# A change to a kernel

A Trainium2 kernel in Tile. Each change is traced through the code before it is run; then its result is given, and at the end why.

## The inputs

From the reference program:

~~~python
D_MODEL = 1024
BATCH = 1
SEQ = 1024
DEPTH = 1
RET_HEADS = 4
RET_DK = 256
RET_DV = 512
RET_CHUNK = 128
RET_QK_W = RET_HEADS * RET_DK
RET_V_W = RET_HEADS * RET_DV
ATT_GROUPS = ((128, 1), (512, 4), (2048, 16))
N_ATT_GROUPS = len(ATT_GROUPS)
ATT_HEADS_PER_GROUP = 4
ATT_HEAD_DIM = 128
ATT_GROUP_W = ATT_HEADS_PER_GROUP * ATT_HEAD_DIM
N_ATT_HEADS = N_ATT_GROUPS * ATT_HEADS_PER_GROUP
REL_BUCKETS = 32
REL_MAX_DIST = 2048
D_FF = 4 * D_MODEL
N_BRANCHES = 2
RMS_EPS = 1e-6
GN_EPS = 1e-5
ROPE_BASE = 10000.0
IN_SIZES = ([RET_QK_W, RET_QK_W, RET_V_W, RET_V_W]
            + [ATT_GROUP_W] * (3 * N_ATT_GROUPS)
            + [D_MODEL] * N_BRANCHES)
IN_COLS = sum(IN_SIZES)
IN_OFFSETS = [sum(IN_SIZES[:i + 1]) for i in range(len(IN_SIZES) - 1)]
kernel_name = "hybrid_retention_dilated_attn_block"
_drawn_inputs = setup_inputs
def setup_inputs(seed: int = 0) -> dict:
    key = jax.random.key(seed)
    ks = jax.random.split(key, 18)
    nrm = jax.random.normal
    f32 = jnp.float32
    return {
        "x": nrm(ks[0], (BATCH, SEQ, D_MODEL), f32),
        "c": nrm(ks[1], (BATCH, D_MODEL), f32),
        "w_ada": nrm(ks[2], (DEPTH, D_MODEL, 6 * D_MODEL), f32) * D_MODEL ** -0.5,
        "b_ada": nrm(ks[3], (DEPTH, 6 * D_MODEL), f32) * 0.02,
        "norm1_g": 1.0 + 0.02 * nrm(ks[4], (DEPTH, D_MODEL), f32),
        "w_in": nrm(ks[5], (DEPTH, D_MODEL, IN_COLS), f32) * D_MODEL ** -0.5,
        "rel_bias": nrm(ks[6], (REL_BUCKETS, N_ATT_HEADS), f32) * 0.5,
        "ret_gn_g": 1.0 + 0.02 * nrm(ks[7], (DEPTH, RET_V_W), f32),
        "ret_gn_b": 0.02 * nrm(ks[8], (DEPTH, RET_V_W), f32),
        "w_ret_out": nrm(ks[9], (DEPTH, RET_V_W, D_MODEL), f32) * RET_V_W ** -0.5,
        "w_att_out": nrm(ks[10], (DEPTH, ATT_GROUP_W, D_MODEL), f32) * ATT_GROUP_W ** -0.5,
        "w_o": nrm(ks[11], (DEPTH, D_MODEL, D_MODEL), f32) * D_MODEL ** -0.5,
        "norm2_g": 1.0 + 0.02 * nrm(ks[12], (DEPTH, D_MODEL), f32),
        "w_ff1": nrm(ks[13], (DEPTH, D_MODEL, D_FF), f32) * D_MODEL ** -0.5,
        "w_ff2": nrm(ks[14], (DEPTH, D_FF, D_MODEL), f32) * D_FF ** -0.5,
        "norm_f_g": 1.0 + 0.02 * nrm(ks[15], (D_MODEL,), f32),
    }
def setup_inputs(seed=0):
    import zlib
    import numpy as np
    out = dict(_drawn_inputs(seed))
    spreads = {}
    factors = {'norm1_g': 5.291,
     'ret_gn_g': 21.418,
     'ret_gn_b': 21.525,
     'norm2_g': 13.749,
     'norm_f_g': 21.063,
     'rel_bias': 14.762}
    for name, (base, spread) in spreads.items():
        noise = np.random.default_rng([zlib.crc32(name.encode()), seed]).standard_normal(out[name].shape)
        drawn = base * np.exp(spread * noise) if base else spread * noise
        out[name] = __import__('jax').numpy.asarray(drawn.astype(out[name].dtype))
    for name, factor in factors.items():
        out[name] = (out[name] * factor).astype(out[name].dtype)
    return out
~~~

## The kernel

This version passes the check below. Parts that the changes do not touch are left out, as marked.

~~~python
import math
from contextlib import ExitStack
import numpy as np
import concourse.bass as bass
import concourse.tile as tile
from concourse import mybir
from concourse._compat import with_exitstack
F32 = mybir.dt.float32
F32R = mybir.dt.float32r
AF = mybir.ActivationFunctionType
ALU = mybir.AluOpType
AX = mybir.AxisListType
P = 128
D = 1024
S = 1024
NK = D // P
H = 4
C = 128
NC = S // C
DV = 512
DFF = 4096
NEG = -1e30
RMS_EPS = 1e-6
# ... lines 24 to 37 left out
VC_BADA = 24
VC_GNG = 72
VC_GNB = 88
VC_W = 104
class Steps:
# ... lines 43 to 46 left out
    def mark(self):
        self.gate = sum(len(loads) for loads, _, _ in self.steps)
    def add(self, body, loads=(), manual=False):
        self.steps.append((list(loads), body, manual))
    def run(self, pre):
        nc = self.nc
        flat = [ld for loads, _, _ in self.steps for ld in loads]
        raws = {}
        state = {"issued": 0, "used": 0, "hold": len(flat)}
        def issue(hold=None):
            state["hold"] = hold or state["hold"]
            while state["issued"] < min(state["hold"], state["used"] + self.depth):
                i = state["issued"]
                raw = self.pool.tile([P, 1024], F32, tag="raw", name=f"raw{i}")
                src = flat[i][0]
                nc.sync.dma_start(raw if len(src.shape) == 2 else raw.rearrange("p (a b) -> p a b", a=src.shape[1]), src)
                raws[i] = raw
                state["issued"] += 1
        results = [[] for _ in self.steps]
        def weights_of(s):
            return sum(getattr(p, "weight", False) for _, p in self.steps[s][0])
        def prepare(s, room, only=False):
            if s >= len(self.steps):
                return
            loads = self.steps[s][0]
            while len(results[s]) < len(loads):
                prep = loads[len(results[s])][1]
                if getattr(prep, "weight", False):
                    if room == 0:
                        return
                    room -= 1
                elif only:
                    return
                if state["used"] not in raws:
                    return
                results[s].append(prep(raws.pop(state["used"])))
                state["used"] += 1
                issue()
        pre(issue, lambda room: prepare(0, room), self.gate, len(flat))
        for s, (loads, body, manual) in enumerate(self.steps):
            prepare(s, len(loads))
            mine = weights_of(s)
            args = [r for r in results[s] if r is not None]
            if manual:
                body(lambda room=3 - mine: prepare(s + 1, room), *args)
            else:
                room = 3 - max(mine, 1)
                for t in (s + 1, s + 2):
                    if t < len(self.steps) and room > 0:
                        done = sum(getattr(p, "weight", False) for _, p in self.steps[t][0][:len(results[t])])
                        prepare(t, room - done, t == s + 2)
# ... lines 98 to 102 left out
def block_kernel(ctx, tc, io, stop=None, dbg=None):
    nc = tc.nc
    ctx.enter_context(tc.manual_schedule())
    def fv(t):
        return t.bitcast(F32)
    dram = ctx.enter_context(tc.tile_pool(name="dram", bufs=1, space=bass.MemoryType.DRAM))
    cst = ctx.enter_context(tc.tile_pool(name="cst", bufs=1))
    wraw = ctx.enter_context(tc.tile_pool(name="wraw", bufs=3))
    whl = ctx.enter_context(tc.tile_pool(name="whl", bufs=3))
    ps_ctx = ExitStack()
    PS = {"p": ps_ctx.enter_context(tc.tile_pool(name="psum", bufs=2, space=bass.MemoryType.PSUM))}
    def ps_mm(name):
        return PS["p"].tile([P, 2, 512], F32, tag="mm", bufs=2, name=name)
    def ps_s(name, shape=(P, 512)):
        return PS["p"].tile(list(shape), F32, tag="s", bufs=PS.get("n", 4), name=name)
    def single_banks():
        ps_ctx.close()
        PS["p"] = ctx.enter_context(tc.tile_pool(name="psum1", bufs=8, space=bass.MemoryType.PSUM, reuse_waits="tile"))
        PS["n"] = 8
    vec = cst.tile([P, VC_W], F32, name="vec")
    ct = cst.tile([P, CS_W], F32, name="ct")
    mods = cst.tile([P, 48], F32, name="mods")
    a1 = cst.tile([P, NK], F32, name="a1")
    a2 = cst.tile([P, NK], F32, name="a2")
    dsh = cst.tile([P, NK // 2], F32, name="dsh")
    ident = ct[:, CS_ID:CS_ID + P]
    ones = ct[:, CS_ONE:CS_ONE + 1]
    mhalf = ct[:, CS_MH:CS_MH + 8]
    SH1, SC1, G1, SH2, SC2, G2 = (8 * i for i in range(6))
    steps = Steps(nc, wraw, 3)
    def split_w(raw):
        hi = whl.tile([P, 1024], F32R, tag="wh", name=raw.name + "h")
        lo = whl.tile([P, 1024], F32R, tag="wl", name=raw.name + "l")
        nc.scalar.copy(hi, raw)
        nc.vector.tensor_sub(lo, raw, fv(hi))
        return hi, lo
    split_w.weight = True
    def mm3(outs, w, xs, first, last, skip=False):
        wh, wl = w
        for o, (xh, xl) in zip(outs, xs):
            nc.tensor.matmul(o, wl, xh, start=first, stop=False, skip_group_check=skip)
        for o, (xh, xl) in zip(outs, xs):
            nc.tensor.matmul(o, wh, xl, start=False, stop=False, skip_group_check=skip)
        for o, (xh, xl) in zip(outs, xs):
            nc.tensor.matmul(o, wh, xh, start=False, stop=last, skip_group_check=skip)
    def wk(w, k):
        return w[0][:, k * P:(k + 1) * P], w[1][:, k * P:(k + 1) * P]
    r0 = ExitStack()
    right0 = r0.enter_context(tc.tile_pool(name="right0", bufs=1, side="right"))
    cb = right0.tile([P, 1024], F32, name="cb")
    hpool_ctx = ExitStack()
    hpool = hpool_ctx.enter_context(tc.tile_pool(name="hpool", bufs=1))
    hh = [hpool.tile([P, S], F32R, name=f"hh{k}") for k in range(NK)]
    hl = [hpool.tile([P, S], F32R, name=f"hl{k}") for k in range(NK)]
    def halves(h, l):
        return [(h[:, :512], l[:, :512]), (h[:, 512:], l[:, 512:])]
    hx = [halves(hh[k], hl[k]) for k in range(NK)]
    decay = right0.tile([P, H * C], F32, name="decay")
    cs = right0.tile([P, 2, S], F32, name="cossin")
    st_ctx = ExitStack()
    spool = st_ctx.enter_context(tc.tile_pool(name="spool", bufs=1))
    xt = [spool.tile([P, S], F32, name=f"xt{k}") for k in range(NK)]
# ... lines 165 to 177 stand in the diff
        for b in range(nb):
# ... lines 179 to 186 stand in the diff
        rb = ps_s(name + "rb")
        for b in range(nb):
# ... lines 189 to 272 stand in the diff
                                           accum_out=mods[:, i:i + 1])
            nc.vector.tensor_add(mods[:, i:i + 1], mods[:, i:i + 1], vec[:, VC_BADA + i:VC_BADA + i + 1])
        return prep
    def mod_load(i):
# ... lines 277 to 284 stand in the diff
        ts = slice(0, S) if j is None else slice(512 * j, 512 * j + 512)
        t = xt[k][:, ts]
        nc.vector.scalar_tensor_tensor(t, t, a1[:, k:k + 1], rb1 if j is None else first["rb"][j],
                                       op0=ALU.mult, op1=ALU.mult)
        nc.scalar.activation(hh[k][:, ts], t, AF.Identity, bias=mods[:, SH1 + k:SH1 + k + 1])
    def h1_low(k):
        nc.vector.scalar_tensor_tensor(hl[k], xt[k], mods[:, SH1 + k:SH1 + k + 1], fv(hh[k]),
                                       op0=ALU.add, op1=ALU.subtract)
    def proj_mm(ps, w, ks=range(NK)):
        outs = ps if isinstance(ps, list) else [ps[:, 0, :], ps[:, 1, :]]
        for k in ks:
            mm3(outs, wk(w, k), hx[k], k == 0, k == NK - 1)
    def proj_gen(ps, w):
        for k in range(NK):
            proj_mm(ps, w, [k])
            yield
    def at(gen, n, call):
        for i, _ in enumerate(gen):
            if i == n:
                call()
            yield
    def drain(gen):
        for _ in gen:
            pass
    def weave(main, n, fill, m, lag=0, rest=True):
        done = 0
        for i, _ in enumerate(main):
            while i >= lag and done * (n - lag) < (i + 1 - lag) * m:
                next(fill, None)
                done += 1
        if rest:
            drain(fill)
    ret_ctx = ExitStack()
    R = {}
    def open_ret():
        st_ctx.close()
        R["p"] = ret_ctx.enter_context(tc.tile_pool(name="ret", bufs=1, reuse_waits="tile"))
        R["state"] = R["p"].tile([P, 2, DV], F32, name="state")
        R["sh"] = R["p"].tile([P, 2, DV], F32R, name="stateh")
        R["sl"] = R["p"].tile([P, 2, DV], F32R, name="statel")
    def etile(name, dt=F32):
        return R["p"].tile([P, 1024], dt, tag="E", bufs=8, name=name)
    def vtile(name, dt=F32):
        return R["p"].tile([P, 1024], dt, tag="V", bufs=8, name=name)
    u_d = [dram.tile([P, S], F32, name=f"u{i}") for i in range(16)]
    hd = {}
    def new_head(h):
        hd.clear()
        hd["qk"] = R["p"].tile([P, 4, S], F32, tag="qk", name=f"qk{h}")
    def flat(ps):
        return ps.rearrange("p a b -> p (a b)")
    def rot1(h, i, ps, t=slice(0, S)):
        qk = hd["qk"]
        v = flat(ps) if t == slice(0, S) else ps
        nc.vector.tensor_mul(qk[:, 2 * i, t], v, cs[:, 0, t])
        nc.vector.tensor_mul(qk[:, 2 * i + 1, t], v, cs[:, 1, t])
    def rot2(h, i, ps):
# ... lines 342 to 347 left out
    def wv_prep(raw):
        hi, lo = etile(raw.name + "vh", F32R), etile(raw.name + "vl", F32R)
        nc.scalar.copy(hi, raw)
        nc.vector.tensor_sub(lo, raw, fv(hi))
        return hi, lo
    def jit_qk(h, c):
# ... lines 354 to 356 left out
        nc.scalar.copy(t[:, 0], src)
        nc.gpsimd.tensor_sub(t[:, 1], src, fv(t[:, 0]))
        hd["j", c] = t
    def s_kt(h, c):
        p = R["p"]
        t = hd["j", c]
        ps = ps_s(f"sT{h}{c}")
# ... lines 364 to 368 left out
        pk = ps_s(f"kT{h}{c}", (P, 2, P)) if c < NC - 1 else None
# ... lines 370 to 375 left out
        nc.scalar.copy(sm, ps[:, :C])
        nc.vector.tensor_add(sm, sm, ps[:, C:2 * C])
        nc.vector.tensor_mul(sm, sm, decay[:, h * C:(h + 1) * C])
        nc.scalar.copy(smh, sm)
        nc.vector.tensor_sub(sml, sm, fv(smh))
        hd["s", c] = (smh, sml)
        if pk is not None:
# ... lines 383 to 386 left out
            nc.vector.scalar_tensor_tensor(flat(kl), flat(pk), kd, fv(flat(kh)), op0=ALU.mult, op1=ALU.subtract)
            hd["k", c] = (kh, kl)
    def v_mm(ps, wv, c):
        tok = slice(c * C, (c + 1) * C)
        for k in range(NK):
            w = wv[k // 2]
            ws = slice((k % 2) * 512, (k % 2) * 512 + 512)
# ... lines 394 to 396 left out
    def v_proj(h, wv):
        p = R["p"]
        vh, vl = [], []
        for c in range(0, NC, 2):
# ... lines 401 to 404 left out
        for c in range(NC):
            ps = ps_s(f"v{h}{c}")
            v_mm(ps, wv, c)
            nc.scalar.copy(vh[c], ps)
            nc.vector.tensor_sub(vl[c], ps, fv(vh[c]))
# ... lines 410 to 413 left out
        hd["on"] = [etile(f"on{h}{e}") for e in range(4)]
    def on_T(h, c):
        po = ps_s(f"oT{h}{c}", (P, 4, P))
        on = hd["o", c]
        for e in range(4):
            nc.tensor.transpose(po[:, e, :], on[:, e * P:(e + 1) * P], ident)
        for e in range(4):
            nc.scalar.copy(hd["on"][e][:, c * C:(c + 1) * C], po[:, e, :])
    def u_final(h):
        for e in range(4):
            i = h * 4 + e
            t = hd["on"][e]
            nc.scalar.activation(t, t, AF.Identity, scale=vec[:, VC_GNG + i:VC_GNG + i + 1],
                                 bias=vec[:, VC_GNB + i:VC_GNB + i + 1])
            (nc.gpsimd if e % 2 == 0 else nc.vector).tensor_mul(t, t, hd["srg"][e])
            nc.sync.dma_start(u_d[i], t)
    def chunk(h, c, ahead, w=None):
# ... lines 431 to 435 left out
            hd["rgp"] = ps_mm(f"rg{h}{c}")
        ks = range(4 * (c % 2), 4 * (c % 2) + 4)
        vh, vl = hd["v"][c]
        st, sh, sl = R["state"], R["sh"], R["sl"]
        kvs = []
        if c < NC - 1:
            kh, kl = hd["k", c]
            for i in range(2):
                kv = ps_s(f"kv{h}{c}{i}")
                mm3([kv], (kh[:, i, :], kl[:, i, :]), [(vh, vl)], True, True)
                kvs.append(kv)
        proj_mm(hd["rgp"], hd["rgw"], ks[:2])
        for i, kv in enumerate(kvs):
            if c == 0:
                nc.vector.tensor_copy(st[:, i, :], kv)
            else:
                nc.vector.scalar_tensor_tensor(st[:, i, :], st[:, i, :], float(GAMMA[h] ** C), kv,
                                               op0=ALU.mult, op1=ALU.add)
        ahead(2)
        if c < NC - 1:
            s_kt(h, c + 1)
        po = ps_s(f"o{h}{c}")
        if c > 0:
            t = hd["j", c]
            for i in range(2):
                mm3([po], (t[:, 0, i, :], t[:, 1, i, :]), [(sh[:, i, :], sl[:, i, :])], i == 0, False)
        mm3([po], hd["s", c], [(vh, vl)], c == 0, True)
        if c < NC - 1:
            for i in range(2):
                nc.scalar.copy(sh[:, i, :], st[:, i, :])
                nc.vector.tensor_sub(sl[:, i, :], st[:, i, :], fv(sh[:, i, :]))
        if c + 2 < NC:
            jit_qk(h, c + 2)
        if c > 0:
            on_T(h, c - 1)
        proj_mm(hd["rgp"], hd["rgw"], ks[2:])
        bn = p.tile([P, 6], F32, tag="bn", bufs=2, name=f"bn{h}{c}")
        ba = p.tile([P, 2], F32, tag="ba", bufs=2, name=f"ba{h}{c}")
        gr = p.tile([P, 1], F32, tag="gr", bufs=2, name=f"gr{h}{c}")
        nc.vector.bn_stats(bn, po)
        nc.vector.bn_aggr(ba, bn)
        nc.vector.tensor_scalar(gr, ba[:, 1:2], ct[:, CS_QD2 + h:CS_QD2 + h + 1], GN_EPS, op0=ALU.mult, op1=ALU.add)
        nc.gpsimd.tensor_tensor(gr, gr, mhalf[:, 0:1], op=ALU.pow)
        nc.vector.tensor_mul(gr, gr, ct[:, CS_QD + h:CS_QD + h + 1])
        on = p.tile([P, DV], F32, tag="on", bufs=1, name=f"onm{h}{c}")
        nc.vector.tensor_scalar(on, po, ba[:, 0:1], gr, op0=ALU.subtract, op1=ALU.mult)
        hd["o", c] = on
        if c % 2 == 1:
            nc.scalar.activation(hd["srg"][c // 2], flat(hd["rgp"]), AF.Silu)
    def head_tail(h):
        on_T(h, NC - 1)
        u_final(h)
    def wsplit(ap):
        return ap, split_w
    def step_first(ahead, w0, w1):
        ps0, ps1 = ps_mm("q0"), ps_mm("q1")
        ps2 = []
# ... lines 493 to 500 stand in the diff
                h1_mods(k + 1)
                h1_scale(k + 1)
# ... lines 503 to 511 stand in the diff
                for n, (w, x) in enumerate(((wh, xh), (wh, xl), (wl, xh))):
                    for j in range(2):
                        nc.tensor.matmul(ps0[:, j, :], w[:, :P], x[:, 512 * j:512 * j + 512], start=n == 0, stop=False)
            elif k < NK - 2:
# ... lines 516 to 524 stand in the diff
            if k == 4:
# ... lines 526 to 532 stand in the diff
        first["ps"] = ps0, ps1, ps2
    def early_split(raw):
        hi = whl.tile([P, 1024], F32R, tag="wh", name=raw.name + "h")
# ... lines 536 to 542 stand in the diff
        open_ret()
        new_head(0)
        rot1(0, 0, first["ps"][0])
        rot2(0, 0, first["ps"][1])
        for j, ps in enumerate(first["ps"][2]):
            rot1(0, 1, ps, slice(512 * j, 512 * j + 512))
    steps.add(step_first, [(io["w_rq"][0], early_split), (io["w_rq"][1], early_split)], manual=True)
    steps.add(step_third, [(io["w_rk"][0], early_split)])
    def qk_step(h, which, i):
        def body(w):
            ps = ps_mm(f"qkp{h}{which}{i}")
            if which == 0 and i == 0:
                proj_mm(ps, w, range(0, 4))
                on_T(h - 1, NC - 1)
                proj_mm(ps, w, range(4, 8))
                u_final(h - 1)
                new_head(h)
            else:
                proj_mm(ps, w)
            (rot1, rot2)[i](h, which, ps)
        return body
    later_mods = [G1 + k for k in range(NK)] + [SH2 + k for k in range(NK)] + \
                 [SC2 + k for k in range(NK)] + [G2 + k for k in range(NK)]
    def run_v(h):
        def body(*ws):
            v_proj(h, ws)
        return body
    va_d = [dram.tile([S, 512], F32, name=f"vad{g}") for g in range(3)]
    def att_v(g):
        def body(*ws):
            for c in range(NC):
                ps = ps_s(f"av{g}{c}")
                v_mm(ps, ws, c)
                if c % 2 == 0:
                    t = vtile(f"av{g}{c}")
                o = t[:, DV * (c % 2):DV * (c % 2) + DV]
                nc.scalar.copy(o, ps)
                nc.sync.dma_start(va_d[g][c * C:(c + 1) * C], o)
        return body
    for h in range(H):
        for which in range(2):
            if h > 0 and which == 1:
                steps.add(att_v(h - 1), [(io["w_av"][4 * (h - 1) + j], wv_prep) for j in range(4)])
            for i in range(2):
                if h == 0 and (which, i) != (1, 1):
                    continue
                src = io["w_rq"] if which == 0 else io["w_rk"]
                steps.add(qk_step(h, which, i), [wsplit(src[2 * h + i])])
        steps.add(run_v(h), [(io["w_rv"][4 * h + j], wv_prep) for j in range(4)])
        for c in range(NC):
            steps.add((lambda h, c: lambda ahead, *w: chunk(h, c, ahead, *w))(h, c),
                      ([wsplit(io["w_rg"][4 * h + c // 2])] if c % 2 == 0 else []) + [mod_load(later_mods[8 * h + c])],
                      manual=True)
    A = {}
    att_ctx = ExitStack()
    right_ctx = ExitStack()
    def open_att():
        ret_ctx.close()
# ... lines 601 to 613 left out
    def tok(g, blk):
        return slice(128 * blk, 128 * blk + 128)
    def keys(g, blk):
        if g == 0 and blk > 0 or g == 1 and blk % 2 == 1:
            return slice(128 * (blk - 1), 128 * (blk + 1))
# ... lines 619 to 657 left out
    def att_q(pair, g, a, w, ps, is_q):
        t = "q" if is_q else "k"
        hi, lo = ring(f"{t}h{pair}{g}{a}"), ring(f"{t}l{pair}{g}{a}")
        src, h_, l_ = by_blocks(ps, g), shaped(hi, g), shaped(lo, g)
        if is_q:
            nc.scalar.mul(h_, src, QSCALE)
            nc.vector.scalar_tensor_tensor(l_, src, QSCALE, fv(h_), op0=ALU.mult, op1=ALU.subtract)
        else:
            nc.scalar.copy(h_, src)
            nc.vector.tensor_sub(l_, src, fv(h_))
        A[t, g, a] = (hi, lo)
    def scores_gen(pair, g, a):
# ... lines 670 to 673 left out
        for bank in SB[g]:
            ps = ps_s(f"sc{pair}{g}{a}{bank[0]}")
            col = 0
            cols = []
            for blk in bank:
# ... lines 679 to 681 left out
                cols.append((col, n))
                col += n
            n = cols[0][1]
            if all(x[1] == n for x in cols):
# ... lines 686 to 693 left out
                nb = len(bank)
                nc.vector.tensor_add(out, ps[:, :col].rearrange("p (b x) -> p b x", b=nb),
                                     bias_of(g, a, n == 256)[:, None, :].to_broadcast([P, nb, n]))
# ... lines 697 to 700 left out
    def scores_end(pair, g, a):
# ... lines 702 to 714 left out
        for blk in range(8):
            v = pslice(g, t, blk)[0]
            nc.scalar.activation(v, v, AF.Exp, bias=ng[:, blk:blk + 1], accum_out=st[:, g, blk, 2 + a:3 + a])
# ... lines 718 to 726 left out
    def v_prep(pair, g, j):
        def prep(raw):
# ... lines 729 to 732 left out
            nc.scalar.copy(hi, raw)
            nc.vector.tensor_sub(lo, raw, fv(hi))
# ... lines 735 to 798 left out
    def pv_tr(pair, g, a, bank):
        p, t = A["p"], A["P", g, a]
        pt = ps_s(f"pt{pair}{g}{a}{bank[0]}")
# ... lines 802 to 806 left out
        nc.scalar.copy(ph[:, :n], pt[:, :n])
        nc.vector.tensor_sub(pl[:, :n], pt[:, :n], fv(ph[:, :n]))
        return ph, pl
    def pv_mm(g, a, bank, pt, acc, seen):
        ph, pl = pt
        runs = []
        for i, (q, half, k) in enumerate(bank):
            if runs and runs[-1][2] == k and q == runs[-1][1] + runs[-1][3] and q % 4 != 0:
                runs[-1][3] += 1
            else:
                runs.append([i, q, k, 1])
        for i, q, k, n in runs:
            cs = slice(i * 128, (i + n) * 128)
# ... lines 820 to 822 left out
            first = bk not in seen
            seen.add(bk)
            nc.tensor.matmul(o, v[1], ph[:, cs], start=first, stop=False, skip_group_check=True)
            nc.tensor.matmul(o, v[0], pl[:, cs], start=False, stop=False, skip_group_check=True)
            nc.tensor.matmul(o, v[0], ph[:, cs], start=False, stop=True, skip_group_check=True)
    def pv_end(pair, g, a, acc):
        f = flat(acc)
        sumt = A["P", 0, a][:, :1024]
        if g == 0:
            nc.scalar.copy(sumt, f)
# ... lines 833 to 836 left out
        if g == 2:
# ... lines 838 to 840 left out
            nc.scalar.copy(ah, sumt)
            nc.vector.tensor_sub(al, sumt, fv(ah))
            A["att", h] = (ah, al)
    def pv(pair, *groups):
# ... lines 845 to 859 left out
        for item in items:
            queue.append((*item, pv_tr(pair, *item)))
            yield item is items[2]
            if len(queue) == 3:
                yield mm(*queue.pop(0))
# ... lines 865 to 878 left out
    def att_step(pair, i, is_q):
        g, a = combos[i]
        def body(*args):
# ... lines 882 to 884 left out
            if i == 0 and pair == 0 and is_q:
                for _ in range(4):
                    next(gen)
                on_T(H - 1, NC - 1)
# ... lines 889 to 938 left out
    for pair in range(2):
        for i, (g, a) in enumerate(combos):
            for is_q, src in ((True, io["w_aq"]), (False, io["w_ak"])):
                more = v_loads(0, 1 if is_q else 2) if i == 0 and pair == 1 else []
                steps.add(att_step(pair, i, is_q), [wsplit(src[g * 4 + 2 * pair + a])] + more,
                          manual=i == 0 and pair == 1)
        for n in range(4):
            steps.add(cover_step(pair, n), [wsplit(io["w_gate"][4 * pair + n])] + (v_loads(pair, 0) if n == 3 else []))
# ... lines 947 to 949 left out
    def gate_step(b, i):
        def body(*args):
            w = args[-1]
            ps = ps_mm(f"gate{b}{i}")
            if i == 0:
                weave_pv(at(proj_gen(ps, w), 5, args[0]), NK - 1, 1, 1, 2)
                att_ctx.close()
                G["p"] = gate_ctx.enter_context(
                    tc.tile_pool(name="gates", bufs=1, side="right", reuse_waits="tile"))
# ... lines 959 to 969 left out
    for i in range(8):
        steps.add(gate_step(1, i), [wsplit(io["w_gate"][8 + i])] + (v_loads(1, 1) + v_loads(1, 2) if i == 0 else []),
                  manual=i == 0)
    def open_mh():
        hpool_ctx.close()
        G["mh"] = mh_ctx.enter_context(tc.tile_pool(name="mh", bufs=1, reuse_waits="tile"))
        nc.vector.scalar_tensor_tensor(a2, mods[:, SC2:SC2 + NK], 1.0, vec[:, VC_N2:VC_N2 + NK],
                                       op0=ALU.add, op1=ALU.mult)
        G["mp"] = mh_ctx.enter_context(tc.tile_pool(name="mp", bufs=1, reuse_waits="tile"))
        sh = mods[:, SH2:SH2 + NK].rearrange("p (m j) -> p m j", j=2)
        nc.vector.tensor_sub(dsh, sh[:, :, 0], sh[:, :, 1])
    def mh(name):
        return G["mh"].tile([P, 512], F32R, tag="mh", bufs=32, name=name)
    def u_prep(h, e):
        def prep(raw):
            if h % 2 == 0:
                r = []
                for j in range(2):
                    s = raw[:, 512 * j:512 * j + 512]
                    hi, lo = mh(f"uh{h}{e}{j}"), mh(f"ul{h}{e}{j}")
                    nc.scalar.copy(hi, s)
                    nc.vector.tensor_sub(lo, s, fv(hi))
                    r.append((hi, lo))
            else:
                hi = A["r1"].tile([P, S], F32R, tag="att", bufs=8, name=f"uh{h}{e}")
                lo = A["r1"].tile([P, S], F32R, tag="att", bufs=8, name=f"ul{h}{e}")
                nc.scalar.copy(hi, raw)
                nc.vector.tensor_sub(lo, raw, fv(hi))
# ... lines 998 to 1012 left out
    def ret_out_step(h, j):
        def body(w):
            xs = [G["u", h, e] for e in range(4)]
            for f in range(2):
# ... lines 1017 to 1023 left out
                if h == H - 1:
                    r = []
                    for hf in range(2):
                        s = m[:, 512 * hf:512 * hf + 512]
                        hi, lo = mh(f"mh{i}{hf}"), mh(f"ml{i}{hf}")
                        nc.scalar.copy(hi, s)
                        nc.vector.tensor_sub(lo, s, fv(hi))
                        r.append((hi, lo))
# ... lines 1032 to 1037 left out
    for j in range(4):
        steps.add(att_out_step(j), [wsplit(io["w_att_out"][j])] + behind)
        behind = [(u_d[j], u_prep(0, j))]
    for h in range(H):
        for j in range(4):
            steps.add(ret_out_step(h, j), [wsplit(io["w_ret_out"][4 * h + j])] + behind)
            behind = [(u_d[4 * (h + 1) + j], u_prep(h + 1, j))] if h + 1 < H else []
    def x1_load(f, src=None):
        t = G["p"].tile([P, S], F32, tag="g0", bufs=8, name=f"x1{'r' if src else ''}_{f}")
        nc.sync.dma_start(t, (src or io["xT"])[f])
        G["x1", f] = t
    def norm_acc(x, f, key, pool):
        n = x.shape[1]
        if f == 0:
            acc = pool.tile([P, 512], F32, tag="nacc", bufs=2, name=f"acc{key}")[:, :n]
            nc.scalar.activation(acc, x, AF.Square)
            G["acc", key] = acc
        else:
            sq = pool.tile([P, 512], F32, tag="nsq", bufs=2, name=f"sq{key}{f}")[:, :n]
            nc.scalar.activation(sq, x, AF.Square)
            (nc.vector if f == 7 else nc.gpsimd).tensor_add(G["acc", key], G["acc", key], sq)
    def wo_step(hf, f):
        def body(w):
# ... lines 1061 to 1069 left out
            hs = slice(512 * hf, 512 * hf + 512)
            ps = ps_s(f"wo{hf}{f}")
            for k in range(NK):
                mm3([ps], wk(w, k), [G["m", k][hf]], k == 0, k == NK - 1)
            if hf == 1 and f == 0:
                G["rs"] = rstd_rows(G["acc", "n20"], "n20", G["mp"])
            if hf == 1 and f == 1:
                G["rb"] = rstd_bcast(G["rs"], 0, 4, "n20")
# ... lines 1078 to 1080 left out
            nc.vector.scalar_tensor_tensor(x, ps, mods[:, G1 + f:G1 + f + 1], x, op0=ALU.mult, op1=ALU.add)
# ... lines 1082 to 1089 left out
    def h2_first(ks):
        def low():
            k, t, lo, hi = G.pop("h2low")
            nc.vector.scalar_tensor_tensor(lo, t, mods[:, SH2 + k:SH2 + k + 1], fv(hi), op0=ALU.add, op1=ALU.subtract)
        for k in ks:
            t = G["x1", k][:, :512]
            nc.vector.scalar_tensor_tensor(t, t, a2[:, k:k + 1], G["rb"], op0=ALU.mult, op1=ALU.mult)
            hi, lo = mh(f"h2h{k}"), mh(f"h2l{k}")
            nc.scalar.activation(hi, t, AF.Identity, bias=mods[:, SH2 + k:SH2 + k + 1])
# ... lines 1099 to 1104 left out
    for hf in range(2):
        for f in range(8):
            steps.add(wo_step(hf, f), [wsplit(io["w_o"][f])])
# ... lines 1108 to 1115 left out
    def w1_load(q, part):
        if q < 2:
            t = G["p"].tile([P, 1024], F32, tag="g1", bufs=8, name=f"w1r{q}{part}")
        elif q < 3:
            t = wraw.tile([P, 1024], F32, tag="raw", name=f"w1r{q}{part}")
        else:
            t = G["p"].tile([P, 1024], F32, tag="g0", bufs=8, name=f"w1r{q}{part}")
        nc.sync.dma_start(t, io["w_ff1"][2 * q + part - 1])
        W1[q, part] = t
    def wprep(*items):
        for q, n in items:
# ... lines 1127 to 1136 left out
            tag = wslots.pop(0)
# ... lines 1138 to 1143 left out
            nc.scalar.copy(t[:, :512], src)
            nc.vector.tensor_sub(t[:, 512:], src, fv(t[:, :512]))
            W1[q, n] = t, tag
    def product(q, n, ms=range(4)):
        bank = BANK[n]
        M.setdefault(("ps", q), [None] * 4)
        if M["ps", q][bank] is None:
            M["ps", q][bank] = ps_s(f"f1{q}{bank}")
# ... lines 1152 to 1156 left out
        if ms[-1] == 3 and tag in ("att", "wh", "wl"):
            wslots.append(tag)
    def relu2(q, n, src):
# ... lines 1160 to 1168 left out
        nc.scalar.activation(o, o, AF.Square)
        if n in ("12", "21"):
            nc.sync.dma_start(a_d[2 * q + i], M["out", q][i])
    def post(q, n):
        a, d, b, c = M["ps", q]
        if n == "11":
            M["u", q] = G["mp"].tile([P, 512], F32, tag="nsq", bufs=2, name=f"u{q}")
            nc.scalar.copy(M["u", q], a)
# ... lines 1177 to 1187 left out
    def x_split(name, m, src, pool, tag, bufs, k=None):
# ... lines 1189 to 1194 left out
        if k is None:
            nc.scalar.copy(hi, src)
            return lambda: nc.vector.tensor_sub(lo, src, fv(hi))
        sh = mods[:, SH2 + k:SH2 + k + 1]
        nc.scalar.activation(hi, src, AF.Identity, bias=sh)
        return lambda: nc.vector.scalar_tensor_tensor(lo, src, sh, fv(hi), op0=ALU.add, op1=ALU.subtract)
    def ff1(ahead):
        def t_(k, half):
            return G["x1", k][:, 512 * half:512 * half + 512]
        def norm(k):
            t = t_(k, 1)
            nc.vector.scalar_tensor_tensor(t, t, a2[:, k:k + 1], G["rb"], op0=ALU.mult, op1=ALU.mult)
        single_banks()
        product(0, "11", range(3))
        G["rs"] = rstd_rows(G["acc", "n21"], "n21", G["mp"], lambda: wprep((2, "11"), (2, "s1")))
# ... lines 1210 to 1212 left out
        G["rb"] = rstd_bcast(G["rs"], 0, 4, "n21")
# ... lines 1214 to 1230 left out
        lows = []
        for m in range(4):
            if m > 0:
                norm(2 * m + 1)
            lows.append(x_split("22", m, t_(2 * m + 1, 1), None, "mh", 32, 2 * m + 1))
            t3 = t_(2 * m, 1)
            nc.vector.scalar_tensor_tensor(t3, t3, dsh[:, m:m + 1], t_(2 * m + 1, 1), op0=ALU.add, op1=ALU.subtract)
# ... lines 1238 to 1240 left out
        def t2(m):
            k = 2 * m + 1
            t = t_(k, 1)
            lows[m]()
            nc.vector.scalar_tensor_tensor(t, t, mods[:, SH2 + k:SH2 + k + 1], t_(2 * m, 0), op0=ALU.add, op1=ALU.add)
# ... lines 1246 to 1256 left out
        def t4(m):
            k = 2 * m + 1
            t = t_(k, 0)
            nc.vector.scalar_tensor_tensor(t, t, mods[:, SH2 + k:SH2 + k + 1], t_(k, 1), op0=ALU.add, op1=ALU.subtract)
# ... lines 1261 to 1281 left out
        for i, (q, n) in enumerate(items):
            if q == NQ - 2 and n == "s4":
                first["release all"]()
# ... lines 1285 to 1292 left out
            while sums and len(wslots) > 1:
                wprep(sums.pop(0))
            post(q, n)
            if q == NQ - 1 and n == "12":
                ahead()
        x1_load(6, x1_d)
        x1_load(7, x1_d)
    def a_prep(t):
        def prep(raw):
# ... lines 1302 to 1304 left out
            nc.scalar.copy(hi, raw)
            nc.vector.tensor_sub(lo, raw, fv(hi))
            M["a", t] = (hi, lo)
        return prep
    def ff2(c, j):
        def body(w):
            xs = [halves(*M["a", 4 * c + k]) for k in range(4)]
            for f in range(2):
                i = 2 * j + f
                ps = [ps_s(f"f2{c}{i}{hf}") for hf in range(2)]
                k4_mm(ps, w, f, xs)
                for hf in range(2):
                    x = G["x1", i][:, 512 * hf:512 * hf + 512]
                    nc.vector.scalar_tensor_tensor(x, ps[hf], mods[:, G2 + i:G2 + i + 1], x, op0=ALU.mult, op1=ALU.add)
# ... lines 1319 to 1321 left out
    def last_prep(j):
        def prep(raw):
            for f in range(2):
                src = raw[:, 512 * f:512 * f + 512]
                hi, lo = mh(f"wlh{j}{f}"), mh(f"wll{j}{f}")
                nc.scalar.copy(hi, src)
                nc.vector.tensor_sub(lo, src, fv(hi))
                WL[2 * j + f] = (hi, lo)
        return prep
    def ff2_last(r, j):
        t0, n = RUNS[r]
        hs = slice(t0, t0 + n)
        def body():
            for i in (2 * j, 2 * j + 1):
                ps = ps_s(f"f2l{r}{i}")[:, :n]
# ... lines 1337 to 1340 left out
                nc.vector.scalar_tensor_tensor(x, ps, mods[:, G2 + i:G2 + i + 1], x, op0=ALU.mult, op1=ALU.add)
# ... lines 1342 to 1359 left out
    def fin_rows(r):
        G["rs", r] = rstd_rows(G["acc", f"nf{r}"], f"nf{r}", G["mp"])
    def fin_bcast(r):
        G["rb", r] = rstd_bcast(G["rs", r], 0, RUNS[r][1] // P, f"nf{r}")
    def fin_out(r, tiles):
        t0, n = RUNS[r]
        hs = slice(t0, t0 + n)
        for i in tiles:
# ... lines 1368 to 1370 left out
            nc.vector.scalar_tensor_tensor(o[:, i % 2, :], G["x1", i][:, hs], vec[:, VC_NF + i:VC_NF + i + 1],
                                           G["rb", r], op0=ALU.mult, op1=ALU.mult)
            if i % 2 == 1:
                nc.sync.dma_start(io["out"][i - 1:i + 1].rearrange("f p t -> p f t")[:, :, hs], o)
# ... lines 1375 to 1382 left out
    steps.add(ff1, manual=True)
    behind = [(a_d[t], a_prep(t)) for t in range(4)]
    for c in range(7):
        for j in range(4):
            steps.add(ff2(c, j), [wsplit(io["w_ff2"][4 * c + j])] + behind)
            behind = [(a_d[4 * c + 4 + j], a_prep(4 * c + 4 + j))]
    for r in range(3):
        for j in range(4):
            steps.add(ff2_last(r, j), behind + [(io["w_ff2"][28 + j], last_prep(j))] if r == 0 else [])
# ... lines 1392 to 1395 left out
    right_ctx.close()
def _cols(w):
    k, n = w.shape
    return np.ascontiguousarray(w.reshape(k // P, P, n // P, P).transpose(2, 1, 0, 3)).reshape(n // P, P, -1)
def _pairs(w):
    k, n = w.shape
    t = w.reshape(k // 256, 2, P, n // 256, 2, P).transpose(3, 4, 2, 1, 0, 5)
    return np.ascontiguousarray(t).reshape(n // P, P, -1)
def _k4(w):
    k = w.shape[0]
    t = w.reshape(k // 512, 4, P, 4, 2, P).transpose(0, 3, 2, 4, 1, 5)
    return np.ascontiguousarray(t).reshape(k // 512 * 4, P, 1024)
def _vcols(w, width):
    n = w.shape[1] // width
    kk = 1024 // width
    t = w.reshape(NK // kk, kk, P, n, width).transpose(3, 0, 2, 1, 4)
    return np.ascontiguousarray(t).reshape(n * (NK // kk), P, 1024)
def _vec(v):
    return np.asarray(v).reshape(-1, P).T
def _constants():
    f = np.float32
    half = 128
    inv = (f(10000.0) ** (-np.arange(half, dtype=f) / f(half))).astype(f)
    ang = inv[:, None] * np.arange(S, dtype=f)[None, :]
    cossin = np.stack([np.cos(ang), np.sin(ang)], axis=1).astype(f)
    cst = np.zeros((P, CS_W), f)
    decay = np.zeros((P, H * C), f)
    cst[:, CS_ID:CS_ID + P] = np.eye(P, dtype=f)
    i = np.arange(C, dtype=np.float64)
    for h in range(H):
        lg = math.log(GAMMA[h])
        decay[:, h * C:(h + 1) * C] = \
            np.where(i[None, :] >= i[:, None], np.exp(-lg * (i[:, None] + 1)), 0.0) / 16.0
        cst[:, CS_KDEC + h] = np.exp(lg * (C - 1 - i)) / 16.0
        cst[:, CS_QD + h] = np.exp(lg * (i + 1))
        cst[:, CS_QD2 + h] = np.exp(2 * lg * (i + 1))
    cst[:, CS_ONE] = 1.0
    cst[:, CS_MH:CS_MH + 8] = -0.5
    def bucket(d):
        large = 16 + (np.log(np.maximum(d, 1).astype(f) / f(16)) / f(math.log(2048 / 16)) * f(16)).astype(np.int32)
        return np.where(d < 16, d, np.minimum(large, 31))
    onehot = np.zeros((33, 3, 384), f)
    y = np.arange(384)
    m = 255 - y
    for g, (win, dil) in enumerate(GROUPS):
        if g < 2:
            ok, dist = (m >= 0) & (m <= 128), np.clip(m, 0, 128) * dil
        else:
            ok, dist = (m >= 0) & (m <= 127) & (m % 2 == 0), np.clip(m, 0, 127) // 2 * dil
        onehot[bucket(dist), g, y] = 1.0
        onehot[32, g, ~ok] = NEG
    return {"cossin": cossin, "cst": cst, "decay": decay, "onehot": onehot.reshape(33, -1)}
def pack(x, c, w_ada, b_ada, norm1_g, w_in, rel_bias, ret_gn_g, ret_gn_b,
         w_ret_out, w_att_out, w_o, norm2_g, w_ff1, w_ff2, norm_f_g):
    A = np.asarray
    w = A(w_in)[0]
    att = w[:, 6144:10752].reshape(1024, 3, 3, 512)
# ... lines 1453 to 1461 stand in the diff
        "rel_bias": A(rel_bias),
        "w_rq": _cols(w[:, 0:1024]),
        "w_rk": _cols(w[:, 1024:2048]),
        "w_rv": _vcols(w[:, 2048:4096], 512),
        "w_rg": _cols(w[:, 4096:6144]),
        "w_aq": _cols(att[:, :, 0].reshape(1024, 1536)),
        "w_ak": _cols(att[:, :, 1].reshape(1024, 1536)),
        "w_av": _vcols(att[:, :, 2].reshape(1024, 1536), 512),
        "w_gate": _cols(w[:, 10752:12800]),
        "w_ret_out": _k4(A(w_ret_out)[0]),
        "w_att_out": _k4(A(w_att_out)[0]),
        "w_o": _cols(A(w_o)[0]),
        "w_ff1": _pairs(A(w_ff1)[0]),
        "w_ff2": _k4(A(w_ff2)[0]),
    }
    a.update(_constants())
    return a
def kernel(**inputs):
    import concourse.bacc as _bacc
    from concourse.bass_utils import run_bass_kernel_spmd as _run
    packed = pack(**inputs)
    nc = _bacc.Bacc("TRN2", target_bir_lowering=False, num_devices=1, dynamic_dma_scratch_size=1024)
    arrays, io = {}, {}
    for name, a in packed.items():
        arrays[f"in_{name}_dram"] = a
        io[name] = nc.dram_tensor(f"in_{name}_dram", a.shape, mybir.dt.from_np(a.dtype), kind="ExternalInput").ap()
    io["out"] = nc.dram_tensor("out_0_dram", (NK, P, S), F32, kind="ExternalOutput").ap()
    with tile.TileContext(nc) as tc:
        block_kernel(tc, io)
    r = _run(nc, [arrays], core_ids=[0])
    out = r.results[0]["out_0_dram"].reshape(D, S)
    return np.ascontiguousarray(out.T).reshape(1, S, D)
~~~

## The check

Each version is built for the chip and then run in the instruction-level simulator with its race detector on. The run must end, and the outputs must be finite and agree with the reference within bounds. A version can fail by a data race, a semaphore race, a deadlock, NaN or inf, wrong values, a read of memory that it has not written, or a refusal by the build. The simulator fills memory that was never written with NaN and refuses most reads of bytes that still belong to an earlier tile. Tile gives a tile its slot at its first write; tiles of one tag take their slots in the order in which the code first writes them, while other ready work may be reordered; a deadlock over slots is found when the kernel is built.

## Change 1, to the kernel above

~~~diff
--- before.py
+++ after.py
@@ -165,13 +165,14 @@
     rb1 = spool.tile([P, S], F32, name="rb1")
     brow_d = [dram.tile([12, 384], F32, name=f"browd{g}") for g in range(3)]
     bias_d = [[dram.tile([P, 384], F32, name=f"biasd{g}_{a}") for a in range(4)] for g in range(3)]
-    early = []
-    def early_mod():
-        i = len(early)
-        if i < 16:
-            t = spool.tile([P, 1024], F32, tag="em", bufs=12, name=f"em{i}")
-            nc.sync.dma_start(t, io["w_ada"][(SC1, SH1)[i % 2] + i // 2])
-            early.append(t)
+    early = {}
+    def x4(name):
+        return spool.tile([P, 1024], F32, tag="em", bufs=12, name=name)
+    def early_load(k):
+        for i in (SC1 + k, SH1 + k):
+            early[i] = x4(f"em{i}")
+            nc.sync.dma_start(early[i], io["w_ada"][i])
+        nc.sync.dma_start(xt[k], io["xT"][k])
     def rstd_rows(acc, name, pool, meanwhile=None):
         nb = acc.shape[1] // P
         ss = ps_s(name + "ss")
@@ -179,8 +180,11 @@
             nc.tensor.matmul(ss[:, b:b + 1], acc[:, b * P:(b + 1) * P], ones, start=True, stop=True)
         if meanwhile:
             meanwhile()
+        return rstd_of(ss[:, :nb], name, pool)
+    def rstd_of(ss, name, pool):
+        nb = ss.shape[1]
         rs = pool.tile([P, 8], F32, tag="rs", bufs=2, name=name + "rs")
-        nc.vector.tensor_scalar(rs[:, :nb], ss[:, :nb], 1.0 / D, RMS_EPS, op0=ALU.mult, op1=ALU.add)
+        nc.vector.tensor_scalar(rs[:, :nb], ss, 1.0 / D, RMS_EPS, op0=ALU.mult, op1=ALU.add)
         nc.gpsimd.tensor_tensor(rs[:, :nb], rs[:, :nb], mhalf[:, :nb], op=ALU.pow)
         return rs
     def rstd_bcast(rs, b0, nb, name):
@@ -189,84 +193,65 @@
             nc.tensor.matmul(rb[:, b * P:(b + 1) * P], rs[:, b0 + b:b0 + b + 1].to_broadcast([P, P]),
                              ident, start=True, stop=True)
         return rb[:, :nb * P]
-    NPE = 4
     bs1 = spool.tile([P, NK], F32, name="bs1")
+    ss1 = spool.tile([P, NK], F32, name="ss1")
     rel = spool.tile([P, 12], F32, name="rel")
     onehot = spool.tile([P, 3, 384], F32, name="onehot")
     rows = spool.tile([P, 3, 384], F32, name="rows")
-    crow = spool.tile([P, S], F32, tag="sq", bufs=2, name="crow")[:1]
-    orow = spool.tile([P, S], F32, tag="sq", bufs=2, name="orow")[:1, :P]
-    ccol = spool.tile([P, NK], F32, name="ccol")
-    acc1 = spool.tile([P, S], F32, name="acc1")
-    first = {}
+    crow, orow = x4("crow")[:1], x4("orow")[:1, :P]
+    first = {"lows": []}
     def startup(issue, prepare, n_gate, n_loads):
         first["release"] = lambda: issue(n_gate)
         first["release all"] = lambda: issue(n_loads)
         nc.vector.memset(rel[32:33], 1.0)
         nc.vector.memset(orow, 1.0)
         nc.sync.dma_start(crow, io["c"])
-        nc.sync.dma_start(rel[:32], io["rel_bias"])
-        nc.sync.dma_start(ccol, io["ccol"])
-        for k in range(NK):
-            nc.sync.dma_start(xt[k], io["xT"][k])
-            if k == 2:
+        xn = [x4(f"xn{b}") for b in range(NC)]
+        for b in range(NC):
+            nc.sync.dma_start(xn[b], io["x"][b])
+            if b == 1:
+                nc.sync.dma_start(rel[:32], io["rel_bias"])
                 nc.sync.dma_start(onehot[:33], io["onehot"].rearrange("p (g y) -> p g y", g=3))
-            if k == 4:
+            if b == 4:
                 nc.sync.dma_start(ct, io["cst"])
                 nc.sync.dma_start(vec, io["vec"])
-        for i in range(3):
-            early_mod()
-            early_mod()
-            issue(i + 1)
-        for _ in range(6):
-            early_mod()
+        for k in range(NK):
+            early_load(k)
+            if k < 3:
+                issue(k + 1)
         pc = ps_mm("pc")
         for j in range(2):
             nc.tensor.matmul(pc[:, j, :], orow, crow[:, j * 512:(j + 1) * 512], start=True, stop=True)
         nc.scalar.activation(cb, pc.rearrange("p a b -> p (a b)"), AF.Silu)
-        nc.scalar.activation(ccol, ccol, AF.Silu)
-        for k in range(NK):
-            for j in ((slice(0, S),) if k < NK - 1 else (slice(0, 512), slice(512, S))):
-                if k == 0:
-                    nc.scalar.activation(acc1, xt[k], AF.Square)
-                else:
-                    sq = spool.tile([P, S], F32, tag="sq", bufs=2, name=f"sq{k}")
-                    nc.scalar.activation(sq[:, j], xt[k][:, j], AF.Square)
-                    nc.vector.tensor_add(acc1[:, j], acc1[:, j], sq[:, j])
-            if 2 < k < 6:
-                bias_rows(k - 3)
-        mod1_dve(SC1)
-        rs = rstd_rows(acc1, "n1", spool)
-        mod1_pe(0)
+        for b in range(NC):
+            nc.scalar.activation(xn[b], xn[b], AF.Square, accum_out=ss1[:, b:b + 1])
+        for g in range(3):
+            bias_rows(g)
+        rs = rstd_of(ss1, "n1", spool)
+        mod1(0)
         nc.vector.tensor_scalar_add(bs1, vec[:, VC_BADA + SC1:VC_BADA + SC1 + NK], 1.0)
-        prepare(1)
         h1_mods(0)
         first["rb"] = [rstd_bcast(rs, 4 * j, 4, f"n1{j}") for j in range(2)]
-        mod1_pe(1)
         for j in range(2):
             h1_scale(0, j)
+        prepare(1)
+        mod1(1)
         first["lows"].pop(0)()
-        mod1_dve(SC1 + 1)
         h1_low(0)
-        prepare(1)
     def bias_rows(g):
-        ps = ps_s(f"pb{g}")[:12, :384]
+        ps = first["pb", g] = ps_s(f"pb{g}")[:12, :384]
         nc.tensor.matmul(ps, rel[:33], onehot[:33, g], start=True, stop=True)
-        nc.scalar.copy(rows[:12, g], ps)
     def bias_out():
         for g in range(3):
+            nc.scalar.copy(rows[:12, g], first.pop(("pb", g)))
             nc.sync.dma_start(brow_d[g], rows[:12, g])
         for g in range(3):
             for a in range(4):
                 nc.sync.dma_start(bias_d[g][a], brow_d[g][4 * g + a:4 * g + a + 1].to_broadcast([P, 384]))
-    def mod1_dve(i):
-        t = early[2 * (i % 8) + (i < SC1)]
-        nc.vector.scalar_tensor_tensor(t, t, 1.0, cb, op0=ALU.mult, op1=ALU.mult, accum_out=mods[:, i:i + 1])
-    def mod1_pe(k):
-        ps = first["m", k] = ps_s(f"m{k}")
-        for j in range(NK):
-            nc.tensor.matmul(ps[:, :1], early[2 * k + 1][:, j * P:j * P + P], ccol[:, j:j + 1],
-                             start=j == 0, stop=j == NK - 1)
+    def mod1(k):
+        for i in (SC1 + k, SH1 + k):
+            t = early[i]
+            nc.vector.scalar_tensor_tensor(t, t, 1.0, cb, op0=ALU.mult, op1=ALU.mult, accum_out=mods[:, i:i + 1])
     def mod_prep(i):
         def prep(raw):
             nc.vector.scalar_tensor_tensor(raw, raw, 1.0, cb, op0=ALU.mult, op1=ALU.mult,
@@ -277,8 +262,7 @@
         return io["w_ada"][i], mod_prep(i)
     def h1_mods(k):
         sh = mods[:, SH1 + k:SH1 + k + 1]
-        nc.vector.tensor_add(sh, first.pop(("m", k))[:, :1] if ("m", k) in first else sh,
-                             vec[:, VC_BADA + SH1 + k:VC_BADA + SH1 + k + 1])
+        nc.vector.tensor_add(sh, sh, vec[:, VC_BADA + SH1 + k:VC_BADA + SH1 + k + 1])
         nc.vector.scalar_tensor_tensor(a1[:, k:k + 1], mods[:, SC1 + k:SC1 + k + 1], bs1[:, k:k + 1],
                                        vec[:, VC_N1 + k:VC_N1 + k + 1], op0=ALU.add, op1=ALU.mult)
     def h1_scale(k, j=None):
@@ -493,8 +477,8 @@
         for j, rb in enumerate(first["rb"]):
             nc.scalar.copy(rb1[:, 512 * j:512 * j + 512], rb)
         for k in range(NK):
-            early_mod()
-            early_mod()
+            if k == 0:
+                ahead(1)
             if k < 2:
                 first["lows"].pop(0)()
             if k + 1 < NK:
@@ -503,9 +487,7 @@
                 if k == 0:
                     ahead(1)
                 if k + 2 < NK:
-                    mod1_dve(SC1 + k + 2)
-                    if k + 2 >= NPE:
-                        mod1_dve(SH1 + k + 2)
+                    mod1(k + 2)
                 h1_low(k + 1)
             if k == 0:
                 (wh, wl), (xh, xl) = w0, (hh[0], hl[0])
@@ -516,9 +498,8 @@
                 proj_mm(ps0, w0, [k])
             if k < NK - 2:
                 proj_mm(ps1, w1, [k])
-            if k + 2 < NPE:
-                mod1_pe(k + 2)
             if k == 1:
+                bias_out()
                 ps2 += [ps_s("k0a"), ps_s("k0b")]
             if 0 < k < 5:
                 proj_mm(ps2, first["w"], [k - 1])
@@ -526,7 +507,6 @@
                 first["release"]()
                 nc.sync.dma_start(cs, io["cossin"])
                 nc.sync.dma_start(decay, io["decay"])
-        bias_out()
         proj_mm(ps0, w0, [6, 7])
         proj_mm(ps1, w1, [6, 7])
         proj_mm(ps2, first["w"], [4, 5, 6, 7])
@@ -536,7 +516,7 @@
         lo = whl.tile([P, 1024], F32R, tag="wl", name=raw.name + "l")
         nc.scalar.copy(hi, raw)
         first["w"] = hi, lo
-        first.setdefault("lows", []).append(lambda: nc.vector.tensor_sub(lo, raw, fv(hi)))
+        first["lows"].append(lambda: nc.vector.tensor_sub(lo, raw, fv(hi)))
         return hi, lo
     early_split.weight = True
     def step_third(w):
@@ -1453,9 +1433,8 @@
     a = {
         "xT": np.ascontiguousarray(A(x)[0].T).reshape(NK, P, S),
         "c": A(c).reshape(1, D),
-        "ccol": np.ascontiguousarray(_vec(A(c)[0])),
-        "w_ada": np.concatenate([_cols(A(w_ada)[0][:, :4 * P]),
-                                 np.ascontiguousarray(A(w_ada)[0][:, 4 * P:].T).reshape(44, P, D)]),
+        "x": A(x)[0].reshape(NC, P, D),
+        "w_ada": np.ascontiguousarray(A(w_ada)[0].T).reshape(48, P, D),
         "vec": np.ascontiguousarray(np.concatenate(
             [_vec(A(norm1_g)[0]), _vec(A(norm2_g)[0]), _vec(A(norm_f_g)), _vec(A(b_ada)[0]),
              _vec(A(ret_gn_g)[0]), _vec(A(ret_gn_b)[0])], axis=1)),
~~~

### Trace

1. The hunks, in order.
 - Hunk 1: `early` becomes a dict; `x4` makes `[P, 1024]` tiles of tag `em`, bufs 12. `early_load(k)` issues two `w_ada` loads and the `xt[k]` load on the sync queue.
 - Hunk 2: `rstd_of` is split from `rstd_rows` and takes sums of any source.
 - Hunk 3: `acc1`, `ccol` and tag `sq` go; `ss1` is added. `crow`, `orow` and `xn0..7` join tag `em`. Sums of squares come from ScalarE `accum_out`. `bias_rows` keeps its PSUM tile of tag `s`, and `bias_out` copies it later. `mod1` replaces the DVE and PE forms. One `prepare(1)` in `startup` goes.
 - Hunk 4: `h1_mods` reads only `mods`.
 - Hunks 5 to 7: `ahead(1)` at the top of trip 0, `mod1(k + 2)`, and `bias_out()` at `k == 1`.
 - Hunk 8: `first["lows"]` exists from the start.
 - Hunk 9: `x` is packed by token; `w_ada` is transposed throughout.

2. Packing. `w_ada[i][p, d]` is now W[d, 128i+p] for all 48 blocks. `mod1(k)` multiplies by `cb`, the broadcast Silu(c), and sums over d into `mods[:, i]`, for i = 8+k and k. `h1_mods` adds the bias in place to the SH1 column. `bs1` is written before `h1_mods(0)`. The later `mod_prep` loads use the same layout. Values agree.

3. Norm. `xn[b]` has tokens 128b..128b+127 on partitions, so `Square` with `accum_out=ss1[:, b:b + 1]` gives the token's sum over 1024 features. `rstd_of(ss1)` has nb = 8 and writes `rs[:, :8]`. `rstd_bcast` multiplies the broadcast column by `ident`, giving rs[n] on every row. The column order matches. `ss1` is written by eight activations, one column each, before its reader; `accum_out` on an activation already stands at the `Exp` call. Closed.

4. Does tag `em` cycle? First writes: `orow`, `crow`, `xn0..7` take 10 slots; `em8`, `em0` take slots 11 and 12. The pair of k=1 needs `orow` and `crow` back, which the `pc` matmuls give. The pairs k=2..5 need `xn0..7`, given by the Squares. The pair k=6 needs `em8`, `em0`, read by `mod1(0)`. The pair k=7 needs `em9`, `em1`, read by `mod1(1)`. Those readers need, among others, `crow` (for `cb`), `xn0..7`, `ct`, `vec`, `xt[0]` and the k=1 loads, all earlier on the sync queue than k=6. The writes stand in the code before their releasers, but the releasers sit on other engines and need nothing behind the blocked DMA. This tag has no cycle of its own.

5. Weights. `prepare(1)` splits `raw0`. Then `run` calls `prepare(0, 2)`, which splits `raw1`. Trip 0's first `ahead(1)` splits `raw2` for step 1; the second finds `results[1]` full and does nothing. `lows` gets w0, w1, w2 and is popped in `startup`, trip 0 and trip 1. The hold of 3 keeps `raw3` back until `release` at k == 4. Closed.

6. PSUM tag `s`. `ps_s` uses `bufs=PS.get("n", 4)`, and "n" is set only by `single_banks`, called in `ff1`. With `mm` at 2 tiles of 2 banks, all 8 banks are spoken for, so `s` has four slots. First writes in code order:
 - `pb0`, `pb1`, `pb2`, from `for g in range(3): bias_rows(g)`: three slots.
 - `n10rb`, from `rstd_bcast(rs, 0, 4, "n10")`: the fourth.
 - `n11rb`, from j = 1: the fifth.
`rstd_of` takes no `s` tile, so none is hidden between. The old code read each `pb` in `nc.scalar.copy(rows[:12, g], ps)` directly after its matmul, so those slots came back; that copy now stands in `bias_out`.

7. Who can free a slot for `n11rb`?
 - `pb0..2`: freed by the ScalarE copies in `bias_out`, called at `k == 1` of `step_first`.
 - `n10rb`: read by `h1_scale(0, 0)` and by `nc.scalar.copy(rb1[:, 0:512], rb)` at the top of `step_first`.
The ScalarE order of the code is: Silu, eight Squares, the `hh[0]` activation of `h1_scale(0, 0)`, the `hh[0]` activation of `h1_scale(0, 1)`, the copy in `prepare(1)`, the copy for w1, the two `rb1` copies, and after more work the `rows` copies.

8. Could the `rb1` copy of j=0 free `n10rb` in time? It stands behind the `hh[0]` activation of `h1_scale(0, 1)`. That activation reads `t`, written by VectorE with `first["rb"][1]`, which is `n11rb`. `n11rb` waits for a slot. Could a `rows` copy free one? Those stand further back on the same engine. The ring is: `n11rb` matmul waits for a slot; the slot waits for a ScalarE copy; that copy stands behind an activation that waits for `n11rb`. VectorE is held too, at `h1_scale(0, 1)`, before `mod1(1)`.

9. Could reordering break the ring? The `rows` copies need only `pb`, so a scheduler free to move ready ScalarE work forward could run them early. The kernel enters `tc.manual_schedule()`, which by its name keeps the written order per engine; its code is not printed. The Trainium skill states that the ScalarE queue is strict FIFO, so nothing reorders after the build. Step 4's pattern stays fine under per-engine order, while this one does not, since releaser and blocked work share ScalarE.

10. Remaining places. At `k == 1`, `ps2` takes two `s` tiles after `bias_out`, which frees three; fine were it reached. Space shrinks: `acc1` and the two `sq` buffers leave, and `ss1` adds 32 bytes a partition of data. `bias_out` reads `rows` after its own copies. No GpSimd operand is in PSUM in the new lines.

11. Weighing. Data, weights and tag `em` close. The one open fault is five live tiles of tag `s` on four slots, with every release behind a ScalarE instruction that needs the fifth. With instructions kept in written order per engine it occurs on every schedule, and the build should report it. The doubt is whether ready work on ScalarE may be moved forward. The forecast is a deadlock over PSUM slots.

Verdict before the run: it deadlocks (chance of passing: 32 in 100).

### Result

The version deadlocked.

~~~text
DeadlockException: Deadlock detected!
Tile n11rb_303 (needed by I-304, InstMatmult from kernel.py::193) is waiting for a slot of tag 's' of pool 'psum' (bufs=4); all of that tag's slots are held by n10rb_298, pb0_284, pb1_286, pb2_288.
Tile em15_267 (needed by I-268, InstDMACopy from kernel.py::174) is waiting for a slot of tag 'em' of pool 'spool' (bufs=12); all of that tag's slots are held by em10_240, em11_247, em12_252, em13_257, em14_262, em1_235, em2_242, em3_249, em4_254, em5_259, em6_264, em9_233.
If the tiles on a line above must be live at the same time, raise bufs= for their tag or give some of them another tag.
  line 1468, in kernel: with tile.TileContext(nc) as tc:
~~~

## Trying a fix

Steps 6 to 8 found it: `n11rb` waits for one of four `s` slots, held by `n10rb`, `pb0`, `pb1` and `pb2`. The `em15` line follows, since `mod1(1)` stands behind `h1_scale(0, 1)`. Each `pb` copy must return to `bias_rows`; both `n1` broadcasts must live together.

~~~diff
--- before.py
+++ after.py
@@ -240,9 +240,9 @@
         h1_low(0)
     def bias_rows(g):
-        ps = first["pb", g] = ps_s(f"pb{g}")[:12, :384]
+        ps = ps_s(f"pb{g}")[:12, :384]
         nc.tensor.matmul(ps, rel[:33], onehot[:33, g], start=True, stop=True)
+        nc.scalar.copy(rows[:12, g], ps)
     def bias_out():
         for g in range(3):
-            nc.scalar.copy(rows[:12, g], first.pop(("pb", g)))
             nc.sync.dma_start(brow_d[g], rows[:12, g])
         for g in range(3):
~~~

The three copies now precede the `hh[0]` activations on ScalarE and need only `rel` and `onehot`, loaded early. They free three slots: one serves `n11rb`, two serve `k0a` and `k0b`. VectorE then reaches `mod1(1)`, which frees `em9` and `em1` for `em15` and `em7`. No tile is added. The remaining risk is a later fault hidden behind the build's deadlock, in left-out lines or in values; the printed counts show none. Chance of passing: 88 in 100.

The patched version passed the check.

The run confirms that `n11rb` and `em15` both find slots and that the values hold; the patched version was not run on a chip. The patch cures the fault and gives up only the later place of the three `rows` copies, which stand before the `hh[0]` activations again. "Each `pb` copy must return to `bias_rows`" is too strong: by the code, `n11rb` needs only one `pb` copy to stand on ScalarE before the `hh[0]` activation of `h1_scale(0, 1)`.

## Why change 1 failed

The deciding rule is that a tile takes its slot at its first write and waits there until a slot of its tag is free. It comes from the stated check and the message; the count of four comes from `ps_s`. Before the change, `bias_rows` copied each `pb` directly after its matmul, so no `pb` slot was still held when `rstd_bcast` asked for its two.

On a chip. The build stops while the instructions are being ordered, so no program exists and nothing reaches a chip.

The trace in hindsight. Steps 6 to 8 decided it, and they hold.

Step 1 is false where it says "Hunk 8: `first["lows"]` exists from the start" and "Hunk 9: `x` is packed by token". The diff has ten hunks: the eighth removes the old `bias_out()` call, the ninth drops `setdefault`, the tenth packs `x`. Its line on hunk 4 is too narrow as well: `h1_mods` now takes the shift sum from `mods` alone, but it still reads `vec` and `bs1`.

Step 9 rested on the name of `tc.manual_schedule()`, whose code is not printed; the result settles that doubt for this ring. Step 4 holds: the `em` line is a consequence, and the patched version keeps those lines.

To carry over. When a change delays the read that frees a PSUM tile, count the live tiles of its tag at every later first write before that read. Then check whether every release of that tag's held slots stands, on its engine, behind work that needs the waiting tile.
